# A change to a kernel

A Trainium2 kernel in raw Bass. Each change is traced through the code before it is run; then its result is given, and at the end why.

## The inputs

From the reference program:

~~~python
D_MODEL = 1024
BATCH = 1
SEQ = 1024
DEPTH = 1
CTX_LEN = 256
GRID_W = 64
GDN_HEADS = 4
GDN_DK = 128
GDN_DV = 128
GDN_CONV = 5
GDN_CHUNK = 64
DIFF_HEADS = 4
DIFF_DK = 64
DIFF_DV = 2 * DIFF_DK
Q_BLOCK = 128
ROPE_THETA = 10000.0
D_MIX = GDN_HEADS * GDN_DV + DIFF_HEADS * DIFF_DV
GDN_QK = GDN_HEADS * GDN_DK
GDN_QKV = 2 * GDN_QK + GDN_HEADS * GDN_DV
GDN_Z = GDN_HEADS * GDN_DV
GDN_GATES = 2 * GDN_HEADS
GDN_COLS = GDN_QKV + GDN_Z + 2 * GDN_GATES
DIFF_QK = DIFF_HEADS * 2 * DIFF_DK
DIFF_COLS = 2 * DIFF_QK + DIFF_HEADS * DIFF_DV
IN_COLS = GDN_COLS + DIFF_COLS
MOE_GROUPS = 4
EXPERTS_PER_GROUP = 8
N_EXPERTS = MOE_GROUPS * EXPERTS_PER_GROUP
TOPK_IN_GROUP = 2
D_EXPERT = 512
EXPERT_BLOCK = 128
LN_EPS = 1e-5
NORM_EPS = 1e-6
kernel_name = 'hybrid_gdn_diffattn_hmoe_block'
~~~

The reference program's inputs, by name, type and shape:

~~~text
x: float32 [1, 1024, 1024]
c: float32 [1, 1024]
ctx: float32 [1, 256, 1024]
c_ctx: float32 [1024]
w_ada: float32 [1, 1024, 6144]
b_ada: float32 [1, 6144]
w_in: float32 [1, 1024, 3600]
conv_w: float32 [1, 5, 1536]
gdn_a_log: float32 [1, 2, 4]
gdn_dt_bias: float32 [1, 2, 4]
gdn_norm_w: float32 [1, 128]
diff_lambda: float32 [1, 4, 64]
diff_norm_w: float32 [1, 128]
w_out: float32 [1, 1024, 1024]
ln1_g: float32 [1, 1024]
ln1_b: float32 [1, 1024]
w_router_group: float32 [1, 1024, 4]
b_router_group: float32 [1, 4]
w_router_expert: float32 [1, 1024, 32]
b_router_expert: float32 [1, 32]
w_expert_gate: float32 [1, 32, 1024, 512]
w_expert_up: float32 [1, 32, 1024, 512]
w_expert_down: float32 [1, 32, 512, 1024]
ln2_g: float32 [1, 1024]
ln2_b: float32 [1, 1024]
~~~

## The kernel

This version passes the check below. Parts that the changes do not touch are left out, as marked.

~~~python
import math
from contextlib import ExitStack, contextmanager
import numpy as np
import concourse.bass as bass
from concourse import mybir
F32 = mybir.dt.float32
I32 = mybir.dt.int32
F32R = mybir.dt.float32r
ALU = mybir.AluOpType
ACT = mybir.ActivationFunctionType
AX = mybir.AxisListType.X
P = 128
D = 1024
KD = D // P
SEQ, CTX = 1024, 256
TL, TC = SEQ // P, CTX // P
TT = TL + TC
TOK = SEQ + CTX
H = 4
HD = H * P
DK = 64
NC = 512
# ... lines 23 to 46 left out
G_DECAY, G_NEGC, G_EGC, G_ETOT, G_TAIL = range(GATE_KINDS)
# ... lines 48 to 50 left out
        self.eng, self.sem, self.base, self.n = eng, sem, 0, 0
# ... lines 52 to 66 left out
class Machine:
    def __init__(self, nc, dram):
# ... lines 69 to 71 left out
        self.psum = nc.alloc_psum_tensor("psum", [P, 8 * NC], F32)
        self.keep = {}
    def sb(self, name, shape, dt=F32):
        size = 4 * int(np.prod(shape[1:]))
        t = self.nc.alloc_sbuf_tensor_at(name, shape, dt, offset=self.top)
        self.top += -(-size // 32) * 32
        assert self.top <= self.limit, f"{name} ends at {self.top}"
        return t
    def bank(self, b, n=NC, at=0):
        return self.psum[:, b * NC + at:b * NC + at + n]
    def sem(self, name, lasting=False):
        s = self.nc.alloc_semaphore(name)
        if not lasting:
            self.phase_sems.append(s)
        return s
    def scratch(self, name, shape, dt=F32):
        self.dram[name] = self.nc.dram_tensor(name, shape, dt, kind="Internal").ap()
# ... lines 89 to 91 left out
        last = nc.tensor.matmul(out, a, b, start=(first and n == 0), stop=(final and n == 2))
# ... lines 93 to 99 left out
def layer_norm_stats(nc, dve, link, st, mv, src, plain=False):
    for c in range(2):
        last = nc.vector.bn_stats(st[:, c, :], src[:, c * NC:(c + 1) * NC])
    link(last, plain=plain)
    link(nc.vector.bn_aggr(mv[:, :], st[:, :, :].rearrange("p a b -> p (a b)")))
GROUPS = 3
GW = NMOD // GROUPS
PIECE = GW // 4
class Modulation:
    def __init__(self, m, g, bank, ring, part):
        self.m, self.g, self.bank, self.ring, self.part = m, g, bank, ring, part
        self.loaded = [m.sem(f"ada_loaded{g}_{u}") for u in range(len(ring))]
        self.product, self.kept, self.turned, self.cols_kept = (
            m.sem(f"ada_{n}{g}") for n in ("product", "kept", "turned", "cols_kept"))
# ... lines 114 to 127 left out
    def add_bias(self, dve):
        dve.wait_ge(self.product, KD)
        self.m.nc.vector.tensor_tensor(self.part[:, :], self.m.bank(self.bank), self.part[:, :], ALU.add).then_inc(self.kept, 1)
    def turn(self, pe, chunks, banks):
        m = self.m
        pe.wait_ge(self.kept, 1)
        for j in range(4):
            for c in chunks:
                at = 32 * c
                last = m.nc.tensor.matmul(m.bank(banks[c], 2, 2 * j), self.part[at:at + 32, j * P:(j + 1) * P],
                                          m.keep["ident"][at:at + 32, at:at + 2], start=True, stop=True, tile_position=(at, 0))
        last.then_inc(self.turned, 1)
    def keep_columns(self, dve, chunks, banks, first):
        m, modT = self.m, self.m.keep["modT"]
        dve.wait_ge(self.turned, 1)
# ... lines 143 to 148 left out
        here = self.m.keep["modT"][:, scale * KD:(scale + 1) * KD, :]
        return self.m.nc.vector.tensor_scalar(here, here, 1.0, None, ALU.add)
def normed_input(m):
# ... lines 152 to 158 left out
    m.keep.update(mask=mask, modT=modT, ident=mask[:, 0, :], ones=mask[:, 1, :], tri=[mask[:, 2, :], mask[:, 3, :]],
                  before=mask[:, 4, :], neg=[mask[:, 5, :], mask[:, 6, :]])
    m.keep.update(small=small, eps_ln=small[:, 68:69], eps_norm=small[:, 69:70])
    ident = m.keep["ident"]
# ... lines 163 to 187 left out
    stats, std, shifted, normed, turned = (m.sem("x_" + n) for n in ("stats", "std", "shifted", "normed", "turned"))
# ... lines 189 to 199 left out
    with nc.Block() as block:
# ... lines 201 to 223 left out
        def _(act):
            def deviation(t):
                act.wait_ge(stats, t + 1)
                nc.scalar.activation(sd[t][:, :], mv[t][:, 1:2], ACT.Sqrt, bias=m.keep["eps_ln"]).then_inc(std, 1)
            def norm(t):
                act.wait_ge(shifted, t + 1)
                nc.scalar.activation(xt[t][:, :], xt[t][:, :], ACT.Identity, scale=sd[t][:, :], bias=nb[t][:, :]).then_inc(normed, 1)
            def keep(t):
                act.wait_ge(turned, t + 1)
                nc.scalar.activation(kept_x(t, True), turned_x(t, True), ACT.Copy).then_inc(low_kept, 1)
# ... lines 234 to 256 left out
        def _(pe):
            def turn(t):
                pe.wait_ge(normed, t + 1)
                if t >= 3:
                    pe.wait_ge(low_kept, t - 2)
                    pe.wait_ge(high_kept, t - 2)
                for k in range(KD):
                    last = nc.tensor.transpose(turned_x(t, k < LOW_K)[:, k % LOW_K, :], xt[t][:, k * P:(k + 1) * P], ident)
                last.then_inc(turned, 1)
# ... lines 266 to 285 left out
        def _(dve):
# ... lines 287 to 295 left out
            def keep(t):
                dve.wait_ge(turned, t + 1)
                nc.vector.tensor_copy(kept_x(t, False), turned_x(t, False)).then_inc(high_kept, 1)
# ... lines 299 to 323 left out
            for k in range(KD):
                if k in BY_ACT:
                    dve.wait_ge(by_act, BY_ACT.index(k) + 1)
                    src = made[k]
                else:
                    modulate(k)
                    src = h[k % 2]
                dve.wait_ge(headed, k + 1)
                nc.vector.tensor_tensor(hT_rest[:, k, :], src[:, :], hT_head[:, k, :], ALU.subtract).then_inc(rested, 1)
# ... lines 333 to 355 left out
def delta_inputs(m):
    nc, d, ident, hT_head, hT_rest = (m.nc, m.dram, m.keep["ident"], m.keep["hT_head"], m.keep["hT_rest"])
# ... lines 358 to 388 left out
    turned, kept, summed, rooted = m.sem("c_turned"), m.sem("c_kept"), m.sem("c_summed"), m.sem("c_rooted")
# ... lines 390 to 392 left out
    QK = 2 * H
# ... lines 394 to 399 left out
    with nc.Block() as block:
# ... lines 401 to 409 left out
        def _(pool):
# ... lines 411 to 414 left out
            for c in range(PARTS):
                u, h = c % 2, c % H
                if c >= H:
                    pool.wait_ge(normed if c < QK else kept, c + 1)
                    src = nrm[u] if c < QK else raw[u]
                    dst = d["k" if c < QK else "v"][:, :, h * P:(h + 1) * P].rearrange("t p n -> p t n")
                    pool.dma_start(dst, src[:, :, :]).then_inc(tok_stored[u], 16)
# ... lines 422 to 428 left out
        def _(pe):
# ... lines 430 to 439 left out
            def turn(c):
                pe.wait_ge(silued, c + 1)
                pe.wait_ge(kept, c)
                for t in range(tiles(c)):
                    at = t * P + (gap if t >= TL else 0)
                    last = nc.tensor.transpose(m.psum[:, 3 * NC + t * P:3 * NC + (t + 1) * P],
                                               act_out[c % 2][:, at:at + P], ident)
                last.then_inc(turned, 1)
# ... lines 448 to 477 left out
        def _(act):
            for c in range(PARTS + 1):
                if c:
                    b, u = c - 1, (c - 1) % 2
                    act.wait_ge(conved, b + 1)
                    if b >= 2:
                        act.wait_ge(turned, b - 1)
                    nc.scalar.activation(act_out[u][:, :], conv[u][:, :], ACT.Silu).then_inc(silued, 1)
                if c < PARTS:
# ... lines 487 to 490 left out
                    if c >= H or c < 2:
                        src = m.psum[:, SEQ:TOK] if c >= H else hT_head[:, 0, SEQ:TOK]
                        nc.scalar.activation(padded[u][:, 2 * gap + SEQ:2 * gap + TOK], src, ACT.Copy)
                    nc.scalar.activation(padded[u][:, gap:gap + SEQ], m.psum[:, 0:SEQ], ACT.Copy).then_inc(evac, 1)
                if c == QK + 2:
                    act.wait_ge(m.keep["wt_loaded"][0], 16)
                    for n in range(CH):
                        here = slice(n * KD // CH, (n + 1) * KD // CH)
                        nc.scalar.activation(first_head[:, here, :], first[:, here, 0:NC], ACT.Copy).then_inc(m.keep["d_headed"], 1)
# ... lines 500 to 509 left out
                if c:
                    b, u = c - 1, (c - 1) % 2
                    act.wait_ge(turned, b + 1)
# ... lines 513 to 517 left out
                    nc.scalar.activation(raw[u][:, 0:n, :], m.psum[:, 3 * NC:3 * NC + n * P].rearrange("p (t n) -> p t n", n=P),
                                         ACT.Copy).then_inc(kept, 1)
                    if b < QK:
                        act.wait_ge(summed, b + 1)
                        nc.scalar.activation(sd[:, :], ssq[:, :], ACT.Sqrt, bias=m.keep["eps_norm"]).then_inc(rooted, 1)
        @block.vector
        def _(dve):
# ... lines 525 to 534 left out
            for c in range(PARTS):
# ... lines 536 to 555 left out
                if 1 <= c <= QK:
                    b, u = c - 1, (c - 1) % 2
                    n = tiles(b)
                    dve.wait_ge(kept, b + 1)
# ... lines 560 to 568 left out
                    nc.vector.tensor_reduce(ssq[:, 0:n], nrm[u][:, 0:n, :], AX, ALU.add).then_inc(summed, 1)
# ... lines 570 to 576 left out
def token_inputs(m):
    nc, d, ident = m.nc, m.dram, m.keep["ident"]
# ... lines 579 to 611 left out
    read, roped, turned, turned_kept = (m.sem("d_" + n) for n in ("read", "roped", "turned", "turned_kept"))
    proj, headed, split = (m.keep["d_" + n] for n in ("proj", "headed", "split"))
    kept, stored = m.sem("d_kept"), m.sem("d_stored")
# ... lines 615 to 638 left out
    with nc.Block() as block:
        @block.sync
        def _(sp):
            sp.dma_start(rope[:, :, :, :], d["rope"].rearrange("(t p) (f n) -> p t f n", p=P, f=2)).then_inc(small_loaded, 16)
            sp.dma_start(rg[:, :, :, :], d["rep_gates"].rearrange("p (w r h) -> p w r h", w=2, r=2)).then_inc(g_loaded, 16)
            def store(n):
# ... lines 645 to 647 left out
                else:
                    sp.wait_ge(kept, TT + t + 1)
                sp.dma_start(d["dqT" if g == Q else "z"][t], stage[:, :]).then_inc(stored, 16)
            def store_rows(g, chunks, to):
                sp.wait_ge(ada[g].kept, 1)
# ... lines 653 to 698 left out
        def _(pe):
# ... lines 700 to 704 left out
            def item(n, g, t):
# ... lines 706 to 715 left out
                if n >= 3:
                    pe.wait_ge(*((read, n - 2) if n - 3 < turning else (kept, n - 2 - turning)))
                if g == V and t >= 2:
                    pe.wait_ge(kept, t - 1)
# ... lines 720 to 727 left out
                for a in range(2):
                    for k in range(KD):
                        if ADA_ITEMS[a][k] == n:
                            if a and k == 0:
                                pe.wait_ge(ada[0].kept, 1)
# ... lines 733 to 741 left out
            def turn(n, g, t):
                pe.wait_ge(roped, n + 1)
                if n >= 2:
                    pe.wait_ge(turned_kept, n - 1)
                for h in range(H):
                    last = nc.tensor.transpose(m.bank(5 + n % 2, P, h * P), rc[:, h * P:(h + 1) * P], ident)
                last.then_inc(turned, 1)
                if n == ADA_ITEMS[1][0]:
                    ada[0].turn(pe, (2, 3), SHIFTS)
            in_turn(lambda g: None, item, turn)
        @block.scalar
        def _(act):
            def take_heads(g):
# ... lines 755 to 757 left out
                for c in range(CH):
                    here = slice(c * KD // CH, (c + 1) * KD // CH)
                    nc.scalar.activation(wt_head[g % 2][:, here, 0:span(g)], wt[g % 2][:, here, 0:span(g)], ACT.Copy).then_inc(headed, 1)
# ... lines 761 to 765 left out
            def item(n, g, t):
# ... lines 767 to 771 left out
                if g == V and t == 8:
                    act.wait_ge(ada[0].turned, 1)
                    act.wait_ge(rows_stored[0], 32)
                if g == V and t == 9:
                    act.wait_ge(ada[1].turned, 1)
                    act.wait_ge(rows_stored[1], 32)
                if g == Z:
                    free_stage()
                    nc.scalar.activation(stage[:, :], m.bank(n % 3), ACT.Silu).then_inc(kept, 1)
# ... lines 781 to 788 left out
                nc.scalar.activation(gates[:, t, :], right[:, NC - LEFT:], ACT.Copy).then_inc(kept, 1)
            def soften():
# ... lines 791 to 793 left out
                nc.scalar.activation(ge[:, :, :, :, :], ge[:, :, :, :, :], ACT.Exp).then_inc(exped_e, 1)
                act.wait_ge(exped_e, 1)
                nc.scalar.activation(ge[:, :, :, :, :], ge[:, :, :, :, :], ACT.Ln, bias=1.0).then_inc(softened, 1)
            def exponents():
# ... lines 798 to 801 left out
                nc.scalar.activation(G[:, :, :, G_EGC, :], gc[:, 0], ACT.Exp).then_inc(exped, 1)
                nc.scalar.activation(G[:, :, :, G_ETOT, :], gc[:, 1], ACT.Exp)
                nc.scalar.activation(G[:, :, :, G_TAIL, :], ge[:, 0], ACT.Exp)
            def keep_turned(n, g, t):
                act.wait_ge(turned, n + 1)
                src = m.bank(5 + n % 2)
                if g == K:
                    dst, src = dkT[:, :, t * P:(t + 1) * P], src.rearrange("p (h n) -> p h n", h=H)
# ... lines 810 to 812 left out
                nc.scalar.activation(dst, src, ACT.Copy).then_inc(turned_kept, 1)
# ... lines 814 to 818 left out
        def _(dve):
# ... lines 820 to 831 left out
            def item(n, g, t):
# ... lines 833 to 835 left out
                if n:
                    dve.wait_ge(turned, n)
# ... lines 838 to 861 left out
            def step_gates():
                A, B = range(2)
                g_link = Link(dve, g_own)
                cp, ts = nc.vector.tensor_copy, nc.vector.tensor_scalar
                dve.wait_ge(kept, TT)
# ... lines 867 to 908 left out
class DeltaAhead:
# ... lines 910 to 929 left out
        here = slice(self.tile(r, s) * P, (self.tile(r, s) + 1) * P)
# ... lines 931 to 936 left out
    def decay(self, act, r, s):
        self.pool_row.wait(act, "RM", r, s)
        for h in range(H):
            last = self.m.nc.scalar.activation(self.dec[r][:, h, :], self.rowb[r][s % 2][:, h, :], ACT.Exp,
                                               bias=self.m.keep["G"][:, r, s, G_DECAY, h:h + 1])
        self.act_front.done(last, "dec", r, s)
def delta_rule(m):
# ... lines 944 to 949 left out
    W = [P, H, P]
# ... lines 951 to 953 left out
    def both(name, shape=W):
        return [m.sb(f"e_{name}{r}", shape) for r in R2]
    def ring(name, n, shape=W):
# ... lines 957 to 960 left out
    R, vn, vn2, S, Sx = (both(n) for n in ("R", "vn", "vn2", "S", "Sx"))
# ... lines 962 to 970 left out
    A, B, C, Sb = (lambda r: r), (lambda r: 2 + r), (lambda r: 4 + r), (lambda r: 6 + r)
# ... lines 972 to 1022 left out
    with nc.Block() as block:
        @block.sync
        def _(sp):
# ... lines 1026 to 1029 left out
            def load_kq(r, s):
# ... lines 1031 to 1034 left out
                for src, dst in ((d["kT"], kT), (d["qT"], qT))[:1 + with_out(s)]:
                    sp.dma_start(dst[r][s % 3][:, :, :], src[:, :, here].rearrange("h p n -> p h n")).then_inc(kq_loaded[r][s % 3], 16)
            def load_v(r, s):
                ago(dve_scan, sp, "R", r, s, 2)
                src = d["v"][tile(r, s)].rearrange("p (h n) -> p h n", h=H)
                sp.dma_start(vt[r][s % 2][:, :, :], src).then_inc(v_loaded[r][s % 2], 16)
            def load_k(r, s):
                ago(pe_scan, sp, "KV", r, s, 2)
                src = d["k"][tile(r, s)].rearrange("p (h n) -> p h n", h=H)
                sp.dma_start(kt[r][s % 2][:, :, :], src).then_inc(k_loaded[r][s % 2], 16)
# ... lines 1045 to 1111 left out
        def _(pe):
# ... lines 1113 to 1163 left out
            def X5(r, s):
                act_inv.wait(pe, "P5", r, s)
                dve_inv.wait(pe, "TT4", r, s)
                if s < LAST:
                    dve_front.wait(pe, "AT", r, s + 1)
# ... lines 1169 to 1241 left out
        def _(act):
# ... lines 1243 to 1248 left out
            def EX(r, s):
                dve_front.wait(act, "AT", r, s)
# ... lines 1251 to 1254 left out
            def kept(lv):
# ... lines 1256 to 1289 left out
            for n in ROUNDS:
                for_both(kept(1), n)
                for_both(dec_, n + 1, 1)
                for_both(kept(2), n)
                for_both(kept(3), n)
                for_both(EX, n + 1)
                for_both(kept(4), n)
                for_both(kept(5), n)
# ... lines 1298 to 1302 left out
        def _(dve):
            tt, cp, stt = nc.vector.tensor_tensor, nc.vector.tensor_copy, nc.vector.scalar_tensor_tensor
            identities = compact[:, 0, :].unsqueeze(1).to_broadcast([P, H, B32])
            def AT(r, s):
# ... lines 1307 to 1309 left out
                dve_front.done(tt(at[r][s % 2][:, :, :], heads(B(r)), dec[r][:, :, :], ALU.mult), "AT", r, s)
            def turned(dst, src):
                return nc.vector.transpose(dst[:, :, :].rearrange("p h n -> p (h n)"), src[:, :, :].rearrange("p h n -> p (h n)"))
            def T0(r, s):
# ... lines 1314 to 1320 left out
                dve_front.done(turned(Tc[r][u], TTc[r][u]), "T0", r, s)
# ... lines 1322 to 1326 left out
            def doubled(lv):
                def TL_(r, s):
                    u = s % 2
                    pe_inv.wait(dve, f"X{lv}", r, s)
                    dve_inv.done(tt(Tc[r][u][:, :, :], Tc[r][u][:, :, :], chain(A(r), True), ALU.subtract), f"T{lv}", r, s)
                    dve_inv.wait(dve, f"T{lv}", r, s)
                    dve_inv.done(turned(TTc[r][u], Tc[r][u]), f"TT{lv}", r, s)
# ... lines 1334 to 1375 left out
            for n in ROUNDS:
                for_both(doubled(1), n)
                for_both(vn_, n - 1)
                for_both(AT, n + 1)
# ... lines 1380 to 1390 left out
class Choice:
    def __init__(self, m):
# ... lines 1393 to 1396 left out
        self.E, self.M = m.sb("r_E", [P, 2, TL, NE]), m.sb("r_M", [P, TL, NE], F32R)
# ... lines 1398 to 1400 left out
    def choose(self, dve, a, z):
        nc, n = self.m.nc, z - a
        tt, red = nc.vector.tensor_tensor, nc.vector.tensor_reduce
        here = slice(a, z)
        link = Link(dve, self.own)
        link.base = self.linked
        def wide(ap, w):
            return ap.unsqueeze(2).to_broadcast([P, n, w])
        def first_of(out, values, top_, w):
            tie = self.v["tie"][:, here]
            link(tt(out, values, wide(top_, w), ALU.is_equal))
            link(tt(out, out, self.desc[w].unsqueeze(1).to_broadcast([P, n, w]), ALU.mult))
            link(red(tie, out, AX, ALU.max))
# ... lines 1414 to 1416 left out
        link(tt(lg, lg, self.m.keep["rb"][:, :].unsqueeze(1).to_broadcast([P, n, NG + NE]), ALU.add))
        g, e = self.m.keep["lg"][:, here, 0:NG], self.m.keep["lg"][:, here, NG:]
        link(red(gmax, g, AX, ALU.max))
        link(tt(self.eg[:, here, :], g, wide(gmax, NG), ALU.subtract))
        first_of(oh, g, gmax, NG)
        by_group = oh.unsqueeze(3).to_broadcast([P, n, NG, EG])
        link(tt(self.pick[:, here, :, :], e.rearrange("p t (g e) -> p t g e", g=NG), by_group, ALU.mult))
        link(red(li, self.pick[:, here, :, :].rearrange("p t g e -> p t e g"), AX, ALU.add))
        link(red(m1, li, AX, ALU.max))
        first_of(self.ohs[0][:, here, :], li, m1, EG)
        link(nc.vector.scalar_tensor_tensor(li, self.ohs[0][:, here, :], -BIG, li, ALU.mult, ALU.add))
        link(red(m2, li, AX, ALU.max))
        first_of(self.ohs[1][:, here, :], li, m2, EG)
        for j in range(2):
            last = tt(self.E[:, j, here, :].rearrange("p t (g e) -> p t g e", g=NG), by_group,
                      self.ohs[j][:, here, :].unsqueeze(2).to_broadcast([P, n, NG, EG]), ALU.mult)
        link(last)
        link(tt(self.M[:, here, :], self.E[:, 0, here, :], self.E[:, 1, here, :], ALU.add))
        self.linked += link.n
class HeadOutputs:
    def __init__(self, m):
# ... lines 1438 to 1447 left out
        self.joined, self.rooted, self.normed, self.turned, self.kept, self.rested, self.summed = (
            m.sem("g_" + n, lasting=True) for n in ("joined", "rooted", "normed", "turned", "kept", "rested", "summed"))
        self.linked = 0
    def load(self, sp, t):
        d, u = self.m.dram, t % 2
        if t >= 2:
            sp.wait_ge(self.kept, t - 1)
        for dst, src in ((self.of[u][:, :], d["o"][0, t + TC]), (self.orv[u][:, :], d["o"][1, TT - 1 - t]), (self.z[u][:, :], d["z"][t]),
                         (self.Y[u][:, H:, :].rearrange("p h n -> p (h n)"), d["od"][t])):
            sp.dma_start(dst, src).then_inc(self.loaded[u], 16)
# ... lines 1458 to 1470 left out
    def root(self, act, t):
        ms = self.ms[t % 2][:, :]
        act.wait_ge(self.summed, t + 1)
        self.m.nc.scalar.activation(ms, ms, ACT.Sqrt, bias=self.m.keep["eps_norm"], scale=1.0 / P).then_inc(self.rooted, 1)
    def mix(self, dve, t):
# ... lines 1476 to 1481 left out
        link(tt(self.Y[u][:, H:, :], self.Y[u][:, H:, :], self.ms[u][:, H:].unsqueeze(2).to_broadcast([P, H, P]), ALU.mult))
        self.linked += link.n
        tt(self.Y[u][:, 0:H, :], self.Y[u][:, 0:H, :], self.ms[u][:, 0:H].unsqueeze(2).to_broadcast([P, H, P]), ALU.mult).then_inc(self.normed, 1)
    def turn(self, pe, t):
        m = self.m
        pe.wait_ge(self.normed, t + 1)
        if t:
            pe.wait_ge(self.kept, t)
            pe.wait_ge(self.rested, t)
        for k in range(KD):
            last = m.nc.tensor.transpose(m.psum[:, k * P:(k + 1) * P], self.Y[t % 2][:, k, :], m.keep["ident"])
        last.then_inc(self.turned, 1)
    def keep(self, act, t):
        act.wait_ge(self.turned, t + 1)
        for g in range(2):
            last = self.m.nc.scalar.activation(self.yT[t % 2][:, g * H:(g + 1) * H, :].rearrange("p k n -> p (k n)"), self.m.bank(g),
                                               ACT.Copy, scale=self.m.keep["nw"][:, g:g + 1])
        last.then_inc(self.kept, 1)
    def keep_rest(self, dve, t):
        dve.wait_ge(self.kept, t + 1)
# ... lines 1502 to 1506 left out
def attention(m):
    nc, d, ident = m.nc, m.dram, m.keep["ident"]
# ... lines 1509 to 1514 left out
    m.after = m.top
    m.spare["choice"] = (m.spare["choice"], m.after)
    w_rest = m.keep["w_out_rest"] = nc.alloc_sbuf_tensor_at("w_out_rest", [P, KD, D], F32R, offset=m.top)
    w_out = m.sb("w_out", [P, KD, D])
    w_head = m.keep["w_out_head"] = m.sb("w_out_head", [P, KD, D], F32R)
    nw = m.sb("nw", [P, 2])
    w_loaded, nw_ready = m.sem("w_loaded"), m.sem("nw_ready")
    w_scaled, w_headed, w_rested = m.sem("w_scaled"), m.sem("w_headed"), m.sem("w_rested")
    top = m.top
    m.scratch("od", [TL, P, HD])
    SC = float(DK) ** -0.5
    lsum = m.sb("lsum", [P, 2])
    nlam = m.sb("nlam", [P, 1])
    qT, q_loaded = m.keep["next_q"], m.keep["next_q_loaded"]
# ... lines 1529 to 1535 stand in the diff
    ob = [m.sb(f"f_o{u}", [P, H, P]) for u in range(2)]
    m.keep["nw"] = nw
    m.keep["outputs_at"] = m.top
    outputs = m.keep["outputs"] = HeadOutputs(m)
    assert m.top <= m.high - 4 * 4 * H * P
    lamr = nc.alloc_sbuf_tensor_at("lamr", [P, 4, DK], F32, offset=outputs.rest_at)
    lprod = nc.alloc_sbuf_tensor_at("lprod", [P, 2, DK], F32, offset=outputs.rest_at + 4 * 4 * DK)
    rep_mod = nc.alloc_sbuf_tensor_at("rep_mod", [P, D], F32, offset=outputs.rest_at + 4 * KD * P)
    lam_loaded, dve_lam, act_lam = m.sem("lam_loaded"), m.sem("lam_dve"), m.sem("lam_act")
    stored = [m.sem(f"f_stored{u}") for u in range(2)]
# ... lines 1546 to 1557 stand in the diff
        @block.sync
        def _(sp):
            sp.dma_start(lamr[:, :, :], d["rep_lambda"].rearrange("p (a n) -> p a n", n=DK)).then_inc(lam_loaded, 16)
            def load(t):
                sp.wait_ge(scored[0], H * (t - 1))
                sp.wait_ge(scored[1], H * (t - 1))
                sp.dma_start(qT[t % 2][:, :, :], d["dqT"][t].rearrange("p (h n) -> p h n", h=H)).then_inc(q_loaded[t % 2], 16)
# ... lines 1565 to 1569 left out
            for dst, src in ((nw[:, :], d["norm_cols"]),
                             (rep_mod[:, :], d["mod_rows"][2:3, :].to_broadcast([P, D])),
                             (w_out[:, :, :], d["w_out"].rearrange("(k p) n -> p k n", p=P))):
                sp.dma_start(dst, src).then_inc(w_loaded, 16)
# ... lines 1574 to 1576 left out
                store(t)
                if 2 <= t < 4:
                    sp.wait_ge(stored[t - 2], 16)
                    outputs.load(sp, t - 2)
            for u in range(2):
                sp.wait_ge(stored[u], 16 * (TL // 2))
        @block.gpsimd
# ... lines 1584 to 1589 stand in the diff
                t, h = divmod(n, H)
                if piece == 0:
                    if h == 0:
                        pe.wait_ge(q_loaded[t % 2], 16 * (t // 2) + 16)
                    pe.wait_ge(exped, n)
                    pe.wait_ge(first_exped, n)
                elif piece == 1:
                    pe.wait_ge(rest_exped, n)
                key = piece * NC
                w = min(NC, TOK - key)
                for c in range(2):
                    rows = slice(c * DK, (c + 1) * DK)
                    last = nc.tensor.matmul(scores(c, key, key + w), qT[t % 2][rows, h, :], dkT[rows, h, key:key + w], start=True, stop=True)
                    if piece != 1:
                        last.then_inc((first_scored if piece == 0 else scored)[c], 1)
            def turn(n, g):
# ... lines 1606 to 1664 stand in the diff
                    exp(n + 1, 1, NC, TOK, 1, rest_exped)
                if n == -1:
                    act.wait_ge(dve_lam, 2)
                    nc.scalar.activation(lsum[:, :], lsum[:, :], ACT.Exp).then_inc(act_lam, 1)
                if n in HEAD_AT:
                    k = HEAD_AT.index(n)
                    act.wait_ge(w_scaled, k + 1)
                    nc.scalar.activation(w_head[:, k, :], w_out[:, k, :], ACT.Copy).then_inc(w_headed, 1)
                if 0 <= n - SQUARES < 8:
                    t, part = divmod(n - SQUARES, 4)
                    outputs.squares(act, t, 2 * part, 2 * part + 2)
                elif n == SQUARES + 8:
# ... lines 1677 to 1681 left out
        def _(dve):
            link = Link(dve, own)
            def sum_lambda():
                dve.wait_ge(lam_loaded, 16)
                for w in range(2):
                    last = nc.vector.tensor_tensor(lprod[:, w, :], lamr[:, 2 * w, :], lamr[:, 2 * w + 1, :], ALU.mult)
                last.then_inc(dve_lam, 1)
                dve.wait_ge(dve_lam, 1)
                nc.vector.tensor_reduce(lsum[:, :], lprod[:, :, :], AX, ALU.add).then_inc(dve_lam, 1)
            def join_lambda():
# ... lines 1692 to 1709 stand in the diff
                link(nc.vector.tensor_tensor(x, s1[:, 0:1], s1[:, 1:2], ALU.add))
                link(nc.vector.reciprocal(x, x))
                link(nc.vector.scalar_tensor_tensor(x, r0[:, 0:1], nlam[:, :], x, ALU.mult, ALU.mult))
                nc.vector.scalar_tensor_tensor(A[n % 2][:, :], E[n % 2][1][:, :], x, E[n % 2][0][:, :], ALU.mult, ALU.add
                                               ).then_inc(mixed, 1)
            def keep_tile(t):
                u = t % 2
                dve.wait_ge(summed, H * t + H)
                if t >= 2:
                    dve.wait_ge(stored[u], 16 * (t // 2))
                nc.vector.tensor_tensor(ob[u][:, :, :], m.bank(7).rearrange("p (h n) -> p h n", h=H),
# ... lines 1721 to 1744 stand in the diff
                    nc.vector.tensor_tensor(w_rest[:, k, :], w_out[:, k, :], w_head[:, k, :], ALU.subtract).then_inc(w_rested, 1)
                if n in JOINS:
                    outputs.join(dve, JOINS.index(n))
                if n == HEADS:
                    outputs.mix(dve, 0)
            dve.wait_ge(w_rested, KD)
            outputs.keep_rest(dve, 0)
    m.top = top
def mixed_output(m):
    nc, d, ident, modT = m.nc, m.dram, m.keep["ident"], m.keep["modT"]
# ... lines 1755 to 1764 left out
    def twice(name, shape):
        return [m.sb(f"g_{name}{u}", shape) for u in R2]
# ... lines 1767 to 1782 left out
    with nc.Block() as block:
# ... lines 1784 to 1815 left out
        def _(act):
            def deviation(w, t):
                act.wait_ge(stats[w], t + 1)
                nc.scalar.activation(sd[w][t % 2][:, :], mv[w][t % 2][:, 1:2], ACT.Sqrt, bias=m.keep["eps_ln"]).then_inc(std[w], 1)
            def keep_x(t):
# ... lines 1821 to 1823 left out
                for k in range(KD if t < TL - 1 else KD // 2):
                    if t == TL - 2 and k == 3:
                        deviation(0, TL - 1)
                    last = nc.scalar.activation(h2T[t % 2][:, k, :], m.bank(4 + k // 4)[:, k % 4 * P:(k % 4 + 1) * P], ACT.Identity,
                                                scale=modT[:, 4 * KD + k, 0:1], bias=modT[:, 3 * KD + k, 0:1])
                last.then_inc(x_kept, 1)
            def norm_again(t):
# ... lines 1831 to 1835 left out
                nc.scalar.activation(xn[u][:, :], x1[u][:, :], ACT.Identity, scale=sd[1][u][:, :], bias=nb[u][:, :]).then_inc(x_normed, 1)
            def keep_logits(t):
                act.wait_ge(routed, t + 1)
                nc.scalar.activation(lg[:, t, :], m.bank(6, NG + NE), ACT.Copy).then_inc(lg_kept, 1)
# ... lines 1840 to 1922 left out
        def _(pe):
            def project(t, c):
                pe.wait_ge(outputs.kept, t + 1)
# ... lines 1926 to 1935 left out
            def turn_x(t):
# ... lines 1937 to 1939 left out
                for k in range(KD):
                    last = nc.tensor.transpose(m.psum[:, 4 * NC + k * P:4 * NC + (k + 1) * P], xn[t % 2][:, k * P:(k + 1) * P], ident)
# ... lines 1942 to 1953 left out
            for t in range(TL):
# ... lines 1955 to 1958 left out
                if t + 1 < TL:
                    outputs.turn(pe, t + 1)
# ... lines 1961 to 1968 left out
def expert_loader(m, sp, place, u, copied=None):
# ... lines 1970 to 1972 left out
    def load(n, dst, done):
        src = m.dram[f"w_{n}"].rearrange("e (k p) n -> e p k n", p=P)
        sp.dma_start(dst, one(src, e).rearrange("e p k n -> (e p) k n")).then_inc(done, 16)
# ... lines 1976 to 1987 left out
def routing(m, block):
# ... lines 1989 to 2029 left out
    ordered, order_turned, planned, listed, turned, picked, token_summed, token_ready = (
        m.sem("r_" + n) for n in "ordered order_turned planned listed turned picked token_summed token_ready".split())
# ... lines 2032 to 2049 left out
    def _(dve):
# ... lines 2051 to 2095 left out
        red(lists[:, 0:1], closed[:, :], AX, ALU.add).then_inc(ordered, 1)
# ... lines 2097 to 2100 left out
        cp(plan[0:1, PLAN_EXPERT:PLAN_EXPERT + NE], m.psum[0:1, 6 * NC:6 * NC + NE]).then_inc(planned, 1)
# ... lines 2102 to 2116 left out
        for j in range(2):
            here = slice(j * TL, (j + 1) * TL)
            tt(part_hot[:, here, :], is_part[:, here, :], ids[:, :].unsqueeze(2).to_broadcast([P, TL, QUADS]), ALU.mult)
            tt(row_hot[:, here, :], in_part[:, here].unsqueeze(2).to_broadcast([P, TL, P]),
               small[:, COUNT:COUNT + P].unsqueeze(1).to_broadcast([P, TL, P]), ALU.is_equal).then_inc(picked, 1)
# ... lines 2122 to 2144 left out
        dve.wait_ge(turned, 1)
        cp(ranks[0:1, :], m.psum[0:1, 5 * NC:5 * NC + RANKS]).then_inc(routed, 1)
    @block.scalar
    def _(act):
# ... lines 2149 to 2152 left out
        nc.scalar.activation(eg[:, :, :], eg[:, :, :], ACT.Exp).then_inc(act_did, 1)
        act.wait_ge(lowered, 1)
        nc.scalar.activation(v["e2"][:, :], v["e2"][:, :], ACT.Exp).then_inc(act_did, 1)
    @block.tensor
    def _(pe):
        ones, before = sums_of[:, 0, :], sums_of[:, 1, :]
# ... lines 2159 to 2168 left out
        nc.tensor.matmul(m.psum[0:1, 6 * NC:6 * NC + P], lists[:, 0:1], m.keep["ident"], start=True, stop=True).then_inc(order_turned, 1)
# ... lines 2170 to 2175 left out
        nc.tensor.matmul(m.psum[0:1, 5 * NC:5 * NC + P], lists[:, 1:2], m.keep["ident"], start=True, stop=True).then_inc(turned, 1)
# ... lines 2177 to 2181 left out
def experts(m, block):
    nc, d, ident, modT, plan, ranks, tok = (m.nc, m.dram, *(m.keep[n] for n in ("ident", "modT", "plan", "ranks", "tok")))
# ... lines 2184 to 2199 left out
    nothing = m.sb("i_nothing", [P, D // KD])
# ... lines 2201 to 2253 left out
    def _(sp):
# ... lines 2255 to 2272 left out
        with sp.Fori(0, QUADS - LOW) as j:
            with sp.If(nq < j + LOW + 1):
                sp.dma_start(flat(one(ybq, j + LOW)).rearrange("p (k n) -> p k n", k=KD), nothing[:, :].unsqueeze(1).to_broadcast([P, KD, D // KD])).then_inc(nothing_stored, 16)
# ... lines 2276 to 2333 left out
    def _(act):
        def shape(i, u, ks):
# ... lines 2336 to 2346 left out
        def copy_down(place, b):
            wait_down_loaded(act, place)
            for k in range(KE):
                act.wait_ge(used["down"], b * KE + k + 1)
                nc.scalar.activation(now["down"][:, k, :], down_slot(place, k), ACT.Copy).then_inc(copied["down"], 1)
# ... lines 2352 to 2368 left out
        for k in range(KE):
            nc.scalar.activation(now["down"][:, k, :], raw["down"][:, 0, k, :], ACT.Copy).then_inc(copied["down"], 1)
# ... lines 2371 to 2417 left out
        here, (after, at, counts) = place_of(dve, 0), look(1)
# ... lines 2419 to 2424 left out
def combine(m):
    nc, d, gate, row, ident = m.nc, m.dram, m.keep["gate"], m.keep["row"], m.keep["ident"]
# ... lines 2427 to 2443 left out
    with nc.Block() as block:
        @block.sync
        def _(sp):
            by_dve = 0
            for t in range(TL):
                for here in pieces(t):
                    if t in BY_POOL:
                        sp.wait_ge(pool_ready, BY_POOL.index(t) + 1)
# ... lines 2452 to 2458 left out
        def _(pool):
# ... lines 2460 to 2463 left out
            for t in BY_POOL:
                pool.wait_ge(scaled, BY_POOL.index(t) + 1)
# ... lines 2466 to 2485 left out
        def _(dve):
# ... lines 2487 to 2489 left out
            tt(by_gate[:, :, :, :].rearrange("p j t n -> p (j t) n"), ident.unsqueeze(1).to_broadcast([P, 2 * TL, P]),
               gate[:, :, :].rearrange("p j t -> p (j t)").unsqueeze(2).to_broadcast([P, 2 * TL, P]), ALU.mult).then_inc(diagonal, 1)
# ... lines 2492 to 2501 left out
            def shape(t):
# ... lines 2503 to 2514 left out
        def _(act):
            def deviation(t):
                act.wait_ge(stats, t + 1)
                nc.scalar.activation(sd[t][:, :], mv[t][:, 1:2], ACT.Sqrt, bias=m.keep["eps_ln"]).then_inc(std, 1)
# ... lines 2519 to 2566 left out
def kernel(x, c, ctx, c_ctx, w_ada, b_ada, w_in, conv_w, gdn_a_log, gdn_dt_bias, gdn_norm_w,
# ... lines 2568 to 2593 left out
    for name, a in arrays.items():
        a = arrays[name] = np.ascontiguousarray(a)
        dram[name] = nc.dram_tensor("in_" + name, a.shape, mybir.dt.from_np(a.dtype), kind="ExternalInput").ap()
    dram["out"] = nc.dram_tensor("out", (SEQ, D), F32, kind="ExternalOutput").ap()
# ... lines 2598 to 2600 left out
~~~

## The check

Each version is built for the chip and then run in the instruction-level simulator with its race detector on. The run must end, and the outputs must be finite and agree with the reference within bounds. A version can fail by a data race, a semaphore race, a deadlock, NaN or inf, wrong values, a read of memory that it has not written, or a refusal by the build. The simulator fills memory that was never written with NaN and refuses most reads of bytes that still belong to an earlier tile. The race detector takes semaphore waits and drains, with what follows from them, as order. Queue order serves between TensorE's matmuls and transposes, except in the row-tile case below; on another engine it does not order a compute instruction's write after an earlier compute instruction's read, whatever the distance. It also counts as data races, when nothing orders them, two engines on one PSUM bank and 32-partition quadrant, reads included; two matmuls from different row tiles of one tiling mode into one bank and quadrant; and two Pool instructions in which different Q7 cores both read or both write the same 16 partitions, the cores being counted from each operand's start partition. A wait on an engine's compute instruction covers its earlier compute instructions. Most reads of SBUF or PSUM bytes last written under another tensor's name are refused, padding included.

## Change 1, to the kernel above

~~~diff
--- before.py
+++ after.py
@@ -1529,7 +1529,7 @@
     E = [[m.sb(f"f_E{p}{c}", [P, TOK]) for c in range(2)] for p in range(2)]
     A = [m.sb(f"f_A{p}", [P, TOK]) for p in range(2)]
     AT = [m.sb(f"f_AT{p}", [P, TT, P]) for p in range(2)]
-    mx = [[m.sb(f"f_mx{p}{c}", [P, 3]) for c in range(2)] for p in range(2)]
+    mx = [m.sb(f"f_mx{p}", [P, 2, 3]) for p in range(2)]
     rs = [[m.sb(f"f_rs{p}{c}", [P, 2]) for c in range(2)] for p in range(2)]
     cf = [m.sb(f"f_cf{p}", [P, 1]) for p in range(2)]
     r1 = [m.sb(f"f_r1{u}", [P, H]) for u in range(2)]
@@ -1546,12 +1546,16 @@
     first_scored, scored, maxed = ([m.sem(f"f_{n}{c}") for c in range(2)] for n in ("first_scored", "scored", "maxed"))
     exped, first_exped, rest_exped = m.sem("f_exped0"), m.sem("f_first_exped1"), m.sem("f_rest_exped1")
     mixed, summed, tile_kept = m.sem("f_mixed"), m.sem("f_summed"), m.sem("f_tile_kept")
-    turned, kept = m.sem("f_turned"), m.sem("f_kept")
+    turned, kept = ([m.sem(f"f_{n}{g}") for g in range(3)] for n in ("turned", "kept"))
     own = m.sem("f_dve_link")
-    SCALE_AT, HEAD_AT, REST_AT = range(2, 2 + 3 * KD, 3), range(3, 3 + 3 * KD, 3), range(4, 4 + 3 * KD, 3)
+    HEAD_AT, REST_AT = range(3, 3 + 3 * KD, 3), range(4, 4 + 3 * KD, 3)
     JOINS, SQUARES = (20, 21), 21
     GROUPS = [(0, 4), (4, 4), (8, 2)]
     HEADS = TL * H
+    def turned_at(g):
+        if g == 1:
+            return m.psum[:, 0:6 * NC].rearrange("p (c b n) -> p c b n", c=2, b=3)[:, :, 2, NC // 2:NC]
+        return m.bank(6, GROUPS[g][1] * P).unsqueeze(1)
     def scores(c, a, z):
         return m.psum[:, 3 * c * NC + a:3 * c * NC + z]
     with nc.Block() as block:
@@ -1584,6 +1588,8 @@
         def _(pool):
             pool.wait_ge(w_loaded, 48)
             nc.gpsimd.tensor_scalar(nw[:, 1:2], nw[:, 1:2], 1.0 - LAM_INIT, None, ALU.mult).then_inc(nw_ready, 1)
+            for k in range(KD):
+                nc.gpsimd.tensor_tensor(w_out[:, k, :], w_out[:, k, :], rep_mod[:, :], ALU.mult).then_inc(w_scaled, 1)
         @block.tensor
         def _(pe):
             def score(n, piece):
@@ -1606,59 +1612,59 @@
                 t0, w = GROUPS[g]
                 if g == 0:
                     pe.wait_ge(mixed, n + 1)
-                pe.wait_ge(kept, 3 * n + g)
-                for t in range(t0, t0 + w):
-                    last = nc.tensor.transpose(m.bank(6, P, (t - t0) * P), A[n % 2][:, t * P:(t + 1) * P], ident)
-                last.then_inc(turned, 1)
+                    pe.wait_ge(kept[2], n)
+                elif g == 1:
+                    pe.wait_ge(kept[1], n)
+                else:
+                    pe.wait_ge(kept[0], n + 1)
+                for t in range(w):
+                    here = turned_at(g)[:, t // 2, t % 2 * P:t % 2 * P + P] if g == 1 else turned_at(g)[:, 0, t * P:(t + 1) * P]
+                    last = nc.tensor.transpose(here, A[n % 2][:, (t0 + t) * P:(t0 + t + 1) * P], ident)
+                last.then_inc(turned[g], 1)
             def apply(n, g):
                 t0, w = GROUPS[g]
                 h = n % H
                 if g == 0 and h == 0:
                     pe.wait_ge(tile_kept, n // H)
-                pe.wait_ge(kept, 3 * n + g + 1)
+                pe.wait_ge(kept[g], n + 1)
                 for t in range(t0, t0 + w):
                     last = nc.tensor.matmul(m.bank(7, P, h * P), AT[n % 2][:, t, :], dv[:, t, h * P:(h + 1) * P],
                                             start=(t == 0), stop=(t == TT - 1))
                 if g == 2:
                     last.then_inc(summed, 1)
             for n in range(-1, HEADS + 2):
-                ends_tile = n >= H + 1 and (n - 2) % H == H - 1
                 if n + 1 < HEADS:
-                    score(n + 1, 0)
-                    score(n + 1, 1)
+                    for piece in range(3):
+                        score(n + 1, piece)
+                if 0 <= n - 1 < HEADS:
+                    turn(n - 1, 0)
+                    turn(n - 1, 1)
                 if n == HEADS + 1:
                     outputs.turn(pe, 0)
-                if ends_tile:
-                    apply(n - 2, 2)
-                if 0 <= n - 1 < HEADS:
-                    turn(n - 1, 0)
-                if n + 1 < HEADS:
-                    score(n + 1, 2)
-                if 0 <= n - 1 < HEADS:
-                    turn(n - 1, 1)
-                if 0 <= n - 2 and not ends_tile:
+                if 0 <= n - 2:
+                    apply(n - 2, 1)
                     apply(n - 2, 2)
                 if 0 <= n - 1 < HEADS:
                     apply(n - 1, 0)
                     turn(n - 1, 2)
-                    apply(n - 1, 1)
         @block.scalar
         def _(act):
             def exp(n, c, a, z, part, done):
                 act.wait_ge(maxed[c], n + 1)
-                nc.scalar.activation(E[n % 2][c][:, a:z], scores(c, a, z), ACT.Exp, bias=mx[n % 2][c][:, 2:3],
+                nc.scalar.activation(E[n % 2][c][:, a:z], scores(c, a, z), ACT.Exp, bias=mx[n % 2][:, c, 2:3],
                                      scale=SC, accum_out=rs[n % 2][c][:, part:part + 1]).then_inc(done, 1)
             def keep(n, g):
                 t0, w = GROUPS[g]
-                act.wait_ge(turned, 3 * n + g + 1)
-                nc.scalar.activation(AT[n % 2][:, t0:t0 + w, :].rearrange("p t n -> p (t n)"), m.bank(6, w * P), ACT.Copy
-                                     ).then_inc(kept, 1)
+                act.wait_ge(turned[g], n + 1)
+                src = turned_at(g)
+                nc.scalar.activation(AT[n % 2][:, t0:t0 + w, :].rearrange("p (c t) n -> p c (t n)", c=src.shape[1]), src, ACT.Copy
+                                     ).then_inc(kept[g], 1)
             for n in range(-1, HEADS + 2):
                 if 0 <= n - 2:
+                    keep(n - 2, 1)
                     keep(n - 2, 2)
                 if 0 <= n - 1 < HEADS:
                     keep(n - 1, 0)
-                    keep(n - 1, 1)
                 if n + 1 < HEADS:
                     exp(n + 1, 0, 0, TOK, 0, exped)
                     exp(n + 1, 1, 0, NC, 0, first_exped)
@@ -1692,18 +1698,20 @@
                 dve.wait_ge(act_lam, 1)
                 link(nc.vector.tensor_tensor(nlam[:, :], lsum[:, 1:2], lsum[:, 0:1], ALU.subtract))
                 link(nc.vector.tensor_scalar(nlam[:, :], nlam[:, :], -LAM_INIT, None, ALU.add))
-            def first_max(n, c):
-                dve.wait_ge(first_scored[c], n + 1)
-                nc.vector.tensor_reduce(mx[n % 2][c][:, 0:1], scores(c, 0, NC), AX, ALU.max)
+            def first_max(n):
+                for c in range(2):
+                    dve.wait_ge(first_scored[c], n + 1)
+                both = m.psum[:, 0:6 * NC].rearrange("p (c x) -> p c x", c=2)[:, :, 0:NC]
+                nc.vector.tensor_reduce(mx[n % 2][:, :, 0], both, AX, ALU.max)
             def rest_max(n, c):
-                x = mx[n % 2][c]
+                x = mx[n % 2][:, c, :]
                 dve.wait_ge(scored[c], n + 1)
                 link(nc.vector.tensor_reduce(x[:, 1:2], scores(c, NC, TOK), AX, ALU.max))
                 nc.vector.tensor_scalar(x[:, 2:3], x[:, 0:1], x[:, 1:2], -SC, ALU.max, ALU.mult).then_inc(maxed[c], 1)
             def mix(n):
                 u, h, (r0, s1), x = n // H % 2, n % H, rs[n % 2], cf[n % 2][:, :]
                 if n >= 2:
-                    dve.wait_ge(turned, 3 * (n - 1))
+                    dve.wait_ge(turned[2], n - 1)
                 dve.wait_ge(exped, n + 1)
                 dve.wait_ge(rest_exped, n + 1)
                 nc.vector.reciprocal(r1[u][:, h:h + 1], r0[:, 0:1])
@@ -1721,24 +1729,17 @@
                                         r1[u][:, :].unsqueeze(2).to_broadcast([P, H, P]), ALU.mult).then_inc(tile_kept, 1)
             for n in range(-1, HEADS + 2):
                 if n + 1 < HEADS:
-                    first_max(n + 1, 0)
-                    first_max(n + 1, 1)
+                    first_max(n + 1)
+                    rest_max(n + 1, 0)
+                    rest_max(n + 1, 1)
                 if n >= H + 1 and (n - 2) % H == H - 1:
                     keep_tile((n - 2) // H)
-                if n + 1 < HEADS:
-                    rest_max(n + 1, 0)
-                    rest_max(n + 1, 1)
                 if n == -1:
                     sum_lambda()
                 if n == 0:
                     join_lambda()
                 if 0 <= n < HEADS:
                     mix(n)
-                if n in SCALE_AT:
-                    k = SCALE_AT.index(n)
-                    if k == 0:
-                        dve.wait_ge(w_loaded, 48)
-                    nc.vector.tensor_tensor(w_out[:, k, :], w_out[:, k, :], rep_mod[:, :], ALU.mult).then_inc(w_scaled, 1)
                 if n in REST_AT:
                     k = REST_AT.index(n)
                     dve.wait_ge(w_headed, k + 1)
~~~

### Trace

**Step 1. Hunks in order.**
- `mx` becomes two [P, 2, 3] tiles instead of four [P, 3] tiles.
- `turned` and `kept` become three semaphores each. `SCALE_AT` goes. `turned_at` is added: group 1 is the upper half of two banks, groups 0 and 2 are bank 6.
- Pool takes the eight `w_out` multiplies by `rep_mod`.
- PE: `turn` and `apply` use new waits, and the loop is reordered so that all three score pieces come first.
- ACT: `exp` takes its bias from the new `mx`; `keep` reads `turned_at(g)`; keep(n-2, 1) moves into the next trip.
- DVE: one `first_max` covers both c, `mix` waits on `turned[2]`, `rest_max` comes before `keep_tile`, and the scaling block goes.

**Step 2. `mx` on DVE.** `nc.vector.tensor_reduce(mx[n % 2][:, :, 0], both, AX, ALU.max)` has a PSUM input viewed as [P, 2, 512] (banks 0 and 3) and a [P, 2] output with step 3. There is one PSUM input, and the partition dim is untouched. The column is read by `x[:, 0:1]` in the last instruction of `rest_max`, behind a `link` on a later DVE instruction, whose wait covers the earlier reduce. Overwriting `mx[(n+1) % 2]` at trip n requires that exp(n-1) has read it; `first_scored` at n+2 follows PE's waits `exped` and `first_exped` >= n+1, which come from exp(n), later on ACT. This closes.

**Step 3. Pool scaling.** Pool waits `w_loaded` >= 48, so all three loads have landed, `w_out` and `rep_mod` included. Each multiply touches another k and has SBUF operands only. ACT waits `w_scaled` >= k + 1 with HEAD_AT 3, 6, ..., 24, and the increments come from one engine. DVE reads `w_out` only after `w_headed`, which follows `w_scaled`. `rep_mod` lies in the `outputs.rest_at` area; `outputs.keep_rest(dve, 0)`, which writes in that area, comes after `dve.wait_ge(w_rested, KD)`, which follows every multiply. No removed wait is missed.

**Step 4. Shapes of `turned_at`.** For g = 1, `m.psum[:, 0:3072]` viewed as (c 2, b 3, n 512) at b = 2, n 256..511 gives [P, 2, 256]: bank 2 columns 256-511 and bank 5 columns 256-511. PE's `[:, t // 2, t % 2 * P: ...]` for t = 0..3 gives four [P, 128] slices, two per bank. ACT's destination is `p (c t) n -> p c (t n)` with c = 2, so [P, 2, 256]. For g = 0 and 2 the unsqueeze gives [P, 1, 512] and [P, 1, 256]. Source and destination agree, and the columns hold no scores, since TOK = 1280 uses 0-255 of banks 2 and 5.

**Step 5. Deadlock.** At trip n PE needs:
- for score(n+1): exp(n), from ACT trip n-1;
- for turn(n-1, 0): mix(n-1), from DVE trip n-1, and `kept[2]` >= n-1, from ACT trip n, which needs only turn(n-2, 2) from PE trip n-1;
- for turn(n-1, 1): `kept[1]` >= n-1, likewise;
- for apply(n-1, 0) and turn(n-1, 2): keep(n-1, 0), which needs turn(n-1, 0), already issued.

DVE `keep_tile` needs `summed` from apply(n-2, 2), and PE's path there does not need trip n of `keep_tile`; apply(n-1, 0) with h = 0 comes after it. At n = 1 all `kept` thresholds for turn(0, 0) and turn(0, 1) are 0. At n = HEADS + 1 = 33, keeps and applies of 31 remain. No cycle appears.

**Step 6. Accumulation in bank 7.** Head n-2 ends with groups 1 and 2 before apply(n-1, 0) issues `start=(t == 0)`. The page on PSUM in the Trainium skill says such a first matmul clears the bits of the whole bank in the written quadrants; since the previous head is already complete, nothing is lost.

**Step 7. Banks 2 and 5 shared by transposes and scores.** Does anything keep PE's turn(n-1, 1) apart from readers of scores(n+1)? Take n = 1.
- PE issues score(2, 0), score(2, 1), score(2, 2). Piece 2 writes banks 2 and 5, columns 0-255, and increments `scored[c]` to 3.
- PE then waits `mixed` >= 1 and `kept[2]` >= 0, runs turn(0, 0) in bank 6, waits `kept[1]` >= 0, and transposes into banks 2 and 5, columns 256-511, all 128 partitions.
- DVE in trip 1 runs `first_max(2)`, then `rest_max(2, 0)`: `dve.wait_ge(scored[c], n + 1)`, that is >= 3, then reads scores(0, 512, 1280), which includes bank 2. `rest_max(2, 1)` reads bank 5.

`mixed` = 1 comes from mix(0) at the end of DVE trip 0, before `rest_max(2)`. So PE's transposes wait for nothing after that reduce, and the reduce waits only for score matmuls issued before the transposes. Neither is ordered after the other. The columns are disjoint, but the bank and all four quadrants are the same.

The PSUM page says a TensorE write and a VectorE read on one bank and quadrant collide even at disjoint columns; the check counts this as a data race. It recurs in every trip up to n = 31.

**Step 8. The other side of the same sharing.** ACT's `exp(n + 1, 0, 0, TOK, ...)` reads bank 2, and exp of NC..TOK for c = 1 reads bank 5. Their waits are on `maxed`, from DVE. ACT's keep(n-1, 0) precedes them and needs `turned[0]`, which comes before turn(n-1, 1), so they are not ordered after it either.

A second pair: ACT keep(n-2, 1) at trip n reads the upper halves of banks 2 and 5, while PE's score(n+1, 2) writes the lower halves. PE waited for `exped` and `first_exped` >= n + 1, and for `rest_exped` >= n + 1, which are exp(n) of ACT trip n-1, before that keep. For n = 2, keep(0, 1) and score(3, 2) are unordered. This is another collision.

**Step 9. Bank 6 and `AT`.** turn(n-1, 0) waits `kept[2]` >= n-1, and turn(n-1, 2) waits `kept[0]` >= n, so bank 6 alternates safely. keep(n-2, 1) overwrites `AT[n % 2]` after turn(n-2, 1), which lies behind apply(n-4, 1) on the PE queue. `mix` waits `turned[2]` >= n-1, issued after groups 0 and 1 of that head. These close.

**Step 10. Weighing.** Values, shapes and semaphore counts hold together, and no build refusal shows. The fault met first is the missing order between turn(0, 1) on PE and `rest_max(2, c)` on DVE in banks 2 and 5, with ACT's `exp` and `keep` adding the same kind of pair. The missing order holds on every schedule, because no wait joins the two sides. The forecast is a data race, in the form of a PSUM bank conflict.

Verdict before the run: it fails with a data race (chance of passing: 4 in 100).

### Result

The version failed with a data race.

~~~text
PsumBankConflict: PSUM bank conflict (core 0): DVE READ(psum) and the earlier PE WRITE(psum) both use PSUM bank 2, partitions 0-31, and nothing orders them: the earlier instruction is PE instruction #5982 and engine DVE is only synchronized with PE instructions through #5975.
Prior Instruction I-11058 :  PE Matmult out=[dt.float32@psum_set+1408:[[4096, 128], [1, 128]]] in=[dt.float32@mask_49_set:[[896, 128], [1, 128]], dt.float32@f_A0_10919_set+640:[[1280, 128], [1, 128]]] start_tensor_calc=True stop_tensor_calc=True is_transpose=True tile_size=(128, 128) tile_position=(0, 0) 
Current Instruction I-12691 : DVE TensorReduce wait:S[f_scored0]>=3 out=[dt.float32@f_mx0_10923_set+1:[[6, 128], [1, 1]]] in=[dt.float32@psum_set+512:[[4096, 128], [1, 768]]] op=AluOpType.max axis=AxisListType.X  update:S[f_dve_link]++1
~~~

## Trying a fix

Step 7 names this pair: the transpose at psum+1408 takes `f_A0` column 640, so turn(0, 1), against `rest_max(2, 0)` behind `f_scored0` >= 3. Banks 2 and 5 need turns: transpose, keep, then piece 2. That also mends step 8's pairs.

~~~diff
--- before.py
+++ after.py
@@ -1635,9 +1635,12 @@
             for n in range(-1, HEADS + 2):
                 if n + 1 < HEADS:
-                    for piece in range(3):
-                        score(n + 1, piece)
+                    score(n + 1, 0)
+                    score(n + 1, 1)
                 if 0 <= n - 1 < HEADS:
                     turn(n - 1, 0)
                     turn(n - 1, 1)
+                if n + 1 < HEADS:
+                    pe.wait_ge(kept[1], max(n, 0))
+                    score(n + 1, 2)
                 if n == HEADS + 1:
                     outputs.turn(pe, 0)
@@ -1662,8 +1665,8 @@
             for n in range(-1, HEADS + 2):
                 if 0 <= n - 2:
-                    keep(n - 2, 1)
                     keep(n - 2, 2)
                 if 0 <= n - 1 < HEADS:
                     keep(n - 1, 0)
+                    keep(n - 1, 1)
                 if n + 1 < HEADS:
                     exp(n + 1, 0, 0, TOK, 0, exped)
~~~

Before turn(n-1, 1), PE has waited for exp(n), and in the last trips `kept[2]` supplies that order. Piece 2 then waits for keep(n-1, 1), so `rest_max(n+1)` and exp(n+1) follow both. The new wait could deadlock, but that keep now precedes exp(n+1) on ACT and needs only transposes already issued. Bank 6, `AT` and bank 7 keep their waits. The main risk is a fault elsewhere that the early stop hid. Chance of passing: 88 in 100.

The patched version passed the check.

The pass confirms that the waits order banks 2 and 5 and that no deadlock or hidden fault follows; it was not run on a chip. The patch cures the fault: each transpose, keep and third score piece now takes its turn. It gives up issuing `score(n + 1, 2)` before the transposes and deferring `keep(n - 1, 1)` to the next trip. The shared banks, the merged maximum and the Pool multiplies stay. Neither hunk was tested alone.

## Why change 1 failed

The deciding rule is in the Trainium skill's PSUM page and in the check: accesses by two engines to one bank and 32-partition quadrant conflict when nothing orders them, even at disjoint columns. Before the change the transposes wrote only bank 6, which holds no scores, so the score readers needed no order against them. A chip can be harmed where the two accesses overlap in time: the PSUM page reports error 1004 and mostly wrong data for colliding reads.

The trace in hindsight. The forecast was right. Step 7 decided it.

One number in step 7 is false: "It recurs in every trip up to n = 31". `rest_max(n + 1)` needs n + 1 < 32, so the last such trip is n = 30. In trip 31 `turn(30, 0)`, ahead of `turn(30, 1)` on PE, waits for `mixed` >= 31, which `mix(30)` raises after `rest_max(31)`.

Step 3's statement about the writer of the `outputs.rest_at` area rested on left-out lines, the body of `keep_rest` and the definition of `rest_at`. The patched version leaves the Pool multiplies as they were and passes.

Step 8's two further pairs, ACT `exp` against the transposes and `keep(0, 1)` against `score(3, 2)`, were not reported in the failing run, which stopped at its first conflict. The code bears them out. The patched version orders both: `score(n + 1, 2)` follows the transposes and waits for `keep(n - 1, 1)`, and `exp(n + 1, ...)` follows that score through `scored` and `maxed`.

To carry over. When a change moves transposes into unused columns of a PSUM bank that holds other live data, list every engine that reads or writes that bank and look for an order, by a wait or by what follows from waits, between each pair of accesses from different engines to one bank and quadrant, because disjoint columns give no protection.
